# A change to a kernel

A Trainium2 kernel in Tile. Each change is traced through the code before it is run; then its result is given, and at the end why.

## The inputs

From the reference program:

~~~python
D_MODEL = 1024
BATCH = 1
SEQ = 1024
DEPTH = 1
HEAD_DIM = 64
N_HEADS = D_MODEL // HEAD_DIM
N_KV_HEADS = N_HEADS // 4
ATTN_WIDTH = N_HEADS * HEAD_DIM
KV_WIDTH = N_KV_HEADS * HEAD_DIM
WINDOW = 128
BLOCK = 128
ROT_DIM = HEAD_DIM // 4
ROPE_THETA = 500000.0
RNN_WIDTH = D_MODEL
RNN_BLOCK_WIDTH = 256
RNN_N_BLOCKS = RNN_WIDTH // RNN_BLOCK_WIDTH
LRU_C = 8.0
CONV_WIDTH = 4
NORM_EPS = 1e-6
SPLIT_SIZES = (ATTN_WIDTH, KV_WIDTH, KV_WIDTH, ATTN_WIDTH,
               RNN_WIDTH, RNN_WIDTH,
               D_MODEL, D_MODEL)
IN_WIDTH = sum(SPLIT_SIZES)
SPLIT_POINTS = tuple(int(v) for v in np.cumsum(SPLIT_SIZES)[:-1])
kernel_name = "hybrid_swa_sink_rglru_gated_block"
_drawn_inputs = setup_inputs
def setup_inputs(seed: int = 0) -> dict:
    key = jax.random.key(seed)
    ks = jax.random.split(key, 20)
    f32 = jnp.float32
    nrm = lambda k, shape, scale: jax.random.normal(k, shape, f32) * scale
    s = jax.nn.sigmoid(jnp.zeros(()))
    del s
    a_c = jax.random.uniform(ks[12], (DEPTH, RNN_WIDTH), f32, 0.9, 0.999)
    a_base = a_c ** (1.0 / LRU_C)
    lam = jnp.log(a_base) - jnp.log1p(-a_base)
    return {
        "x": nrm(ks[0], (BATCH, SEQ, D_MODEL), 1.0),
        "c": nrm(ks[1], (BATCH, D_MODEL), 1.0),
        "positions": jnp.broadcast_to(jnp.arange(SEQ, dtype=jnp.int32), (BATCH, SEQ)),
        "w_ada": nrm(ks[2], (DEPTH, D_MODEL, 3 * D_MODEL), 0.1 * D_MODEL ** -0.5),
        "b_ada": nrm(ks[3], (DEPTH, 3 * D_MODEL), 0.01),
        "norm_g": 1.0 + nrm(ks[4], (DEPTH, D_MODEL), 0.02),
        "w_in": nrm(ks[5], (DEPTH, D_MODEL, IN_WIDTH), D_MODEL ** -0.5),
        "attn_sinks": nrm(ks[6], (DEPTH, N_HEADS), 0.5),
        "conv_w": nrm(ks[7], (DEPTH, CONV_WIDTH, RNN_WIDTH), CONV_WIDTH ** -0.5),
        "conv_b": nrm(ks[8], (DEPTH, RNN_WIDTH), 0.01),
        "rg_wa": nrm(ks[9], (DEPTH, RNN_N_BLOCKS, RNN_BLOCK_WIDTH, RNN_BLOCK_WIDTH), RNN_BLOCK_WIDTH ** -0.5),
        "rg_ba": nrm(ks[10], (DEPTH, RNN_WIDTH), 0.01),
        "rg_wx": nrm(ks[11], (DEPTH, RNN_N_BLOCKS, RNN_BLOCK_WIDTH, RNN_BLOCK_WIDTH), RNN_BLOCK_WIDTH ** -0.5),
        "rg_bx": nrm(ks[13], (DEPTH, RNN_WIDTH), 0.01),
        "rg_lambda": lam,
        "w_attn_proj": nrm(ks[14], (DEPTH, ATTN_WIDTH, D_MODEL), ATTN_WIDTH ** -0.5),
        "w_rnn_proj": nrm(ks[15], (DEPTH, RNN_WIDTH, D_MODEL), RNN_WIDTH ** -0.5),
        "w_out": nrm(ks[16], (DEPTH, D_MODEL, D_MODEL), D_MODEL ** -0.5),
        "final_g": 1.0 + nrm(ks[17], (D_MODEL,), 0.02),
    }
def setup_inputs(seed=0):
    import zlib
    import numpy as np
    out = dict(_drawn_inputs(seed))
    spreads = {}
    factors = {'b_ada': 8.0,
     'norm_g': 8.0,
     'attn_sinks': 64.0,
     'conv_b': 200.0,
     'rg_wa': 64.0,
     'rg_ba': 64.0,
     'rg_wx': 5.856,
     'rg_bx': 200.0,
     'rg_lambda': 42.784,
     'w_attn_proj': 8.0,
     'final_g': 25.71}
    for name, (base, spread) in spreads.items():
        noise = np.random.default_rng([zlib.crc32(name.encode()), seed]).standard_normal(out[name].shape)
        drawn = base * np.exp(spread * noise) if base else spread * noise
        out[name] = __import__('jax').numpy.asarray(drawn.astype(out[name].dtype))
    for name, factor in factors.items():
        out[name] = (out[name] * factor).astype(out[name].dtype)
    return out
~~~

## The kernel

This version passes the check below. Parts that the changes do not touch are left out, as marked.

~~~python
import math
from contextlib import ExitStack, nullcontext
from itertools import chain
import numpy as np
import concourse.bass as bass
import concourse.tile as tile
from concourse import mybir
from concourse.masks import make_identity
from concourse._compat import with_exitstack
F32 = mybir.dt.float32
F32R = mybir.dt.float32r
U32 = mybir.dt.uint32
# ... lines 13 to 18 left out
P = 128
S = 1024
D = 1024
KC = 8
HALF = 512
# ... lines 24 to 28 left out
PK_BG, PK_BSH, PK_BSC, PK_NG, PK_CW, PK_CB, PK_BA, PK_BX, PK_LAM = (
# ... lines 30 to 39 left out
SL = [slice(0, HALF), slice(HALF, S)]
@with_exitstack
def tile_hybrid_block(ctx, tc, x, x_t, pk, rows, posr, posi, c_row, w_ss, w_gate, w_main, w_v,
                      w_g, w_ap, w_rp, w_out, out):
    nc = tc.nc
    V, A, G, T = nc.vector, nc.scalar, nc.gpsimd, nc.tensor
    def dma(dst, src, eng=nc.sync):
        dst, src = (a.bitcast(F32) if a.dtype == F32R else a for a in (dst, src))
        return eng.dma_start(dst, src)
# ... lines 49 to 52 left out
    def pool(st, name, bufs=1, **kw):
        return st.enter_context(tc.tile_pool(name=name, bufs=bufs, reuse_waits="tile", **kw))
    const = ctx.enter_context(tc.tile_pool(name="const", bufs=1))
# ... lines 56 to 58 left out
    wp = w_ctx.enter_context(tc.tile_pool(name="wp", bufs=1, side="right"))
    pb_ctx = ExitStack()
    pb = pb_ctx.enter_context(tc.tile_pool(name="pb", bufs=1, space=PSUM, side="right"))
    bk = [pb.tile([P, HALF], F32, name=f"bk{i}")[:] for i in range(4)]
# ... lines 63 to 65 left out
    ident = const.tile([P, P], F32, name="ident")
    rbig = const.tile([P, S], BF16, name="rbig")
    gate_bc = const.tile([P, 2, HALF], F32, name="gate_bc")
# ... lines 69 to 71 left out
    def load_half(src):
        t = wp.tile([P, HALF], F32, tag="r", name="r", bufs=6)
        dma(t[:] if len(src.shape) == 2 else t[:].rearrange("p (a t) -> p a t", a=2), src)
        return t[:]
    def slot():
        return (wp.tile([P, HALF], F32R, tag="wh", name="wh", bufs=5),
                wp.tile([P, HALF], F32R, tag="wl", name="wl", bufs=5))
    def cast(dst, src, scale=1.0):
        if scale == 1.0:
            A.copy(dst[0][:], src)
        else:
            A.activation(dst[0][:], src, AF.Copy, scale=scale)
    def rest(dst, src, scale=1.0):
        if scale == 1.0:
            V.tensor_tensor(out=dst[1][:], in0=src, in1=f32(dst[0][:]), op=ALU.subtract)
        else:
            V.scalar_tensor_tensor(out=dst[1][:], in0=src, scalar=scale, in1=f32(dst[0][:]),
                                   op0=ALU.mult, op1=ALU.subtract)
    def split(dst, src, scale=1.0):
        cast(dst, src, scale)
        rest(dst, src, scale)
        return dst
    def load_w(src, scale=1.0):
        t = [load_half(src[:, SL[i]]) for i in range(2)]
        return [split(slot(), t[i], scale) for i in range(2)]
# ... lines 97 to 111 left out
    wq_d = [tc.dram_tile([P, 7, HALF], F32, name=f"wq_d{c}") for c in range(4)]
# ... lines 113 to 119 left out
    for kc in range(KC):
        for lst, nm in ((hh, "hh"), (hl, "hl")):
            if kc < 4:
                a = hba.tile([P, HALF], F32R, name=f"{nm}a{kc}")
                b = b12.tile([P, HALF], F32R, name=f"{nm}b{kc}")
# ... lines 125 to 134 left out
    def mm_k(ps, w, kc, terms="hl", xh=hh, xl=hl, first=0, last=KC - 1):
# ... lines 136 to 141 left out
        for ww, xx in prods:
            for hf in range(2):
                mm = T.matmul(ps[hf], ww, xx[kc][hf],
# ... lines 145 to 152 left out
    order.enter_context(tc.manual_schedule(engines={ET.PE, ET.Activation, ET.DVE, ET.Pool,
                                                    ET.SP}))
    starts = []
    with ExitStack() as st:
        sp = pool(st, "start", side="right")
        first = [tuple(sp.tile([P, HALF], F32R, name=f"{n}0{i}") for n in ("wh", "wl"))
# ... lines 159 to 197 left out
        make_identity(nc, ident)
# ... lines 199 to 202 left out
        for hf in range(2):
            T.matmul(bk[2 + hf], one[0:1, :], c_row_t[:, SL[hf]], start=True, stop=True)
            A.copy(c_bc[:, SL[hf]], bk[2 + hf])
        def warm(n):
            for _ in range(n):
                T.transpose(bk[2][:, 0:P], one[:], ident[:])
        warm(40)
        def modulate(kc, a):
# ... lines 211 to 218 left out
            elif a:
                A.activation(gsc[:, kc:kc + 1], mods[:, 8 + kc:9 + kc], AF.Identity,
                             scale=pcol(PK_NG, kc), bias=pcol(PK_NG, kc))
        def tiny(name, n=64):
            return sp.tile([P, n], F32, name=name)
        def square(i):
            junk = sp.tile([P, D], BF16, tag="junk", name="junk")
            A.activation(junk[:], xt[i], AF.Square, accum_out=rr[:, i:i + 1])
# ... lines 227 to 231 left out
        def angles():
# ... lines 233 to 262 left out
            cons = [_split_const(u) for _, u in pieces]
            def weighted(name, which):
                t = tiny(name)
                for i, (piece, unit) in enumerate(pieces):
# ... lines 267 to 308 left out
        def table():
            A.activation(csn[:, 0:2, :].rearrange("p a t -> p (a t)"), trf, AF.Sin)
            G.tensor_scalar(out=csn[:, 2, :], in0=csn[:, 1, :], scalar1=-1.0, scalar2=None,
                            op0=ALU.mult)
            for a in range(3):
                dma(cs_d[a * 8:(a + 1) * 8, :].rearrange("f (b t) -> (f b) t", b=16),
                    csn[:, a, :], G)
            dma(cs4_d, cs_d.unsqueeze(1).to_broadcast([24, 4, S]), G)
        def root_of(hf):
            r1 = rr[:, 4 * hf:4 * hf + 4]
            A.activation(r1, r1, AF.Sqrt, scale=1.0 / D, bias=eps[:])
# ... lines 320 to 322 left out
        def scale(i, eng):
            o, r1 = xt[i][:, 0:2 * P], rr[:, i:i + 1]
            if eng is A:
                A.activation(o, o, AF.Copy, scale=r1)
# ... lines 327 to 329 left out
        def turn(kc, hf):
            for j in range(4):
                T.transpose(raw[kc][:, j * P:(j + 1) * P],
                            xt[4 * hf + j][:, kc * P:(kc + 1) * P], ident[:])
        def spread(hf, ps):
            for j in range(4):
                T.transpose(ps[:, j * P:(j + 1) * P],
                            rr[:, 4 * hf + j:4 * hf + j + 1].to_broadcast([P, P]), ident[:])
            A.copy(r_bc[:, SL[hf]], ps)
        def norm(kc):
            V.tensor_tensor(out=xT[kc][:], in0=xT[kc][:], in1=r_bc[:], op=ALU.mult)
        def high(kc, hf):
            A.activation(hh[kc][hf], xT[kc][:, SL[hf]] if kc else raw[0], AF.Identity,
                         scale=gsc[:, kc:kc + 1], bias=mods[:, kc:kc + 1])
        def affine(kc, hf=None):
            dst = xT[kc][:] if hf is None else xT[kc][:, SL[hf]]
            A.activation(dst, dst if hf is None else raw[0], AF.Identity,
                         scale=gsc[:, kc:kc + 1], bias=mods[:, kc:kc + 1])
        def low(kc, hfs=(0, 1)):
# ... lines 349 to 352 left out
        def cast_w(i, h):
            W0[i, h] = first[i] if h else slot()
# ... lines 355 to 361 left out
        def some(n):
            for _ in zip(range(n), steps):
                pass
        def terms_of(kc, hf, accs, terms):
            for i in accs:
                w, ps = starts[i]
                h_, l_ = w[kc // 4]
                cs = slice(kc % 4 * P, (kc % 4 + 1) * P)
                for ww, xs in ((h_, hh), (l_, hh), (h_, hl)):
                    if (xs is hl) == (terms == "l"):
                        T.matmul(ps[hf], ww[:, cs], xs[kc][hf],
                                 start=(kc == 0 and ww is h_ and xs is hh), stop=False)
        some(16)
        square(0)
# ... lines 376 to 379 left out
        square(2)
        some(99)
        square(3)
        root_of(0)
        invert(0)
        for i in range(4):
            scale(i, V)
# ... lines 387 to 401 left out
        A.copy(xT[1][:, SL[0]], raw[1])
        terms_of(0, 0, range(4), "h")
        def unread(n):
            for _ in range(n):
                T.matmul(raw[0], starts[0][0][0][0][:, 0:P], hh[0][0], start=True, stop=True)
        unread(6)
        square(4)
# ... lines 409 to 413 left out
        square(7)
        root_of(1)
        invert(1)
        for i in range(4, 8):
            scale(i, V if i < 6 else A)
# ... lines 419 to 424 left out
        A.copy(xT[1][:, SL[1]], raw[1])
# ... lines 426 to 438 left out
        for kc in range(1, KC):
# ... lines 440 to 443 left out
            else:
                affine(kc)
                for hf in range(2):
                    A.copy(hh[kc][hf], xT[kc][:, SL[hf]])
# ... lines 448 to 483 left out
            if kc in (5, 6, 7):
                for i in ((0,), (1,), (2, 3))[kc - 5]:
                    wv.append(slot())
# ... lines 487 to 500 left out
        V.tensor_tensor(out=b11, in0=b11, in1=b12_, op=ALU.subtract)
        V.tensor_tensor(out=b12_, in0=b12_, in1=b22, op=ALU.subtract)
        V.tensor_tensor(out=b22, in0=b22, in1=b11, op=ALU.add)
        V.tensor_tensor(out=b21, in0=b21, in1=b22, op=ALU.subtract)
    def operand(t):
        A.copy(nh[t][:], xT[t][:])
    def operand_low(t):
        nl[t] = hx.tile([P, S], F32R, tag="X", name="nl")
        V.tensor_tensor(out=nl[t][:], in0=xT[t][:], in1=f32(nh[t][:]), op=ALU.subtract)
# ... lines 510 to 517 left out
    G.memset(ctab[64:128, :], 1.0)
    W["mle"] = const.tile([P, 64], U32, name="mle")
    mf = rpp.tile([P, HALF], F32, tag="rh", name="mf", bufs=2)[:, :P]
    G.memset(mf[:, 0:64], 1.0)
    for e in range(2):
        o = mf[64 * e:64 * e + 64, 0:64]
        G.affine_select(out=o, in_=o, pattern=[[-1, 64]], compare_op=ALU.is_ge, fill=0.0, base=0,
                        channel_multiplier=1)
    G.tensor_copy(W["mle"][:], mf[:, 0:64])
    zero = rpp.tile([P, HALF], F32, tag="rl", name="zero", bufs=2)
    G.memset(zero[:, :2 * P], 0.0)
    for b in range(2):
        dma(ctab[b * 32:(b + 1) * 32, :], cs4_d[0:8].rearrange("f j t -> (f j) t"), G)
    dma(stab[0:32, :], cs4_d[16:24].rearrange("f j t -> (f j) t"), G)
    dma(stab[32:64, :], cs4_d[8:16].rearrange("f j t -> (f j) t"), G)
    for g in range(NG):
        dma(vs_d[g][:, 0:2, :], zero[0:64, :2 * P].rearrange("p (i c) -> p i c", i=2), G)
    def blk(w=HALF):
        return stp.tile([P, HALF], F32, tag="c", name="c", bufs=5)[:, :w]
    def rope_a(src, th, dst):
        t = {}
        def f1():
            t["sw"], t["ra"] = blk(), blk()
            V.tensor_tensor(out=t["ra"], in0=src(), in1=ctab[:, SL[th]], op=ALU.mult)
            A.copy(t["sw"][0:32, :], src()[32:64, :])
            A.copy(t["sw"][32:64, :], src()[0:32, :])
# ... lines 544 to 547 left out
        return [("AD", 1.16, 0.69, f1), ("D", 0, 1.38, f2)] + rope_b(
            lambda: t["ra"], th, dst, 0)
    def rope_b(src, th, dst, r0=P):
        t = {}
        def f1():
            t["h"] = rpp.tile([P, HALF], F32R, tag="rh", name="rhi", bufs=2)
            A.copy(t["h"][:], src())
        def f2():
            t["l"] = rpp.tile([P, HALF], F32R, tag="rl", name="rlo", bufs=2)
            V.tensor_tensor(out=t["l"][:], in0=src(), in1=f32(t["h"][:]), op=ALU.subtract)
            for n_, r in ("h", r0), ("l", r0 + 2 * P):
                if len(dst.shape) == 2:
                    dma(dst[r:r + P, SL[th]], t[n_][:])
                else:
                    dma(dst[8 * th:8 * th + 8, r:r + P, :].rearrange("x p q -> p x q"),
                        t[n_][:].rearrange("p (x q) -> p x q", q=64), G)
# ... lines 564 to 575 left out
    waiting = [], [], []
    def background(d):
        for n, todo in enumerate(waiting * 3):
# ... lines 579 to 588 left out
    def slots(d):
        t = []
        def f():
            t.append(W["slot"])
            return W["slot"] >= t[0] + d
        return f
    def at_slot(t, *steps):
        for i, st_ in enumerate(steps):
            for one in st_ if isinstance(st_, list) else [st_]:
                fixed.setdefault(t + i, []).append(one)
    def ahead(t, *steps):
        for i, st_ in enumerate(steps):
            fixed.setdefault(t + i, [])[:0] = st_ if isinstance(st_, list) else [st_]
    SLOT, GATE = 2.75, 5.5
    ROOMY = (59, 63), (117, 124)
    def product(ps, w, b, first=True):
        h, l = w
        for kc in range(4):
            c = slice(kc * P, (kc + 1) * P)
            for i, (ww, xx_) in enumerate(((h, 0), (l, 0), (h, 1))):
                W["pe"] = T.matmul(ps, ww[:, c], b[kc][xx_],
                                   start=(first and kc == 0 and i == 0),
                                   stop=(kc == 3 and i == 2), skip_group_check=not first)
    class Pair:
        def __init__(self, c, sinks, scale=1.0):
            self.c, self.sinks, self.scale = c, sinks, scale
        def place(self, s, par, last, put_):
            b1, b2, b3 = bk[0], bk[1 + par], bk[3]
            R, O, sc = {}, {}, self.scale
            self.ops, self.banks = O, (b1, b2, b3, bk[2 - par])
# ... lines 619 to 622 left out
            def tsum(dst, a, b, op):
                def f():
                    R[dst] = wp.tile([P, HALF], F32, tag="ws", name="ws", bufs=3)[:]
                    V.tensor_tensor(out=R[dst], in0=R[a], in1=R[b], op=op)
                return "D", 0, 0.69, f
            def hi(n):
                def f1():
                    O[n] = slot()
# ... lines 631 to 634 left out
            SUB, ADD = ALU.subtract, ALU.add
            at_slot(s - 6, [load("A11"), load("A21")], load("A22"), load("A12"))
            put_(s - 2, [hi("A11"), tsum("S1", "A21", "A22", ADD)],
# ... lines 638 to 644 left out
            def keep(n, src):
                def f():
                    T_[n] = stp.tile([P, HALF], F32, tag=n, name=n)
                    A.copy(T_[n][:], src)
                return "A", 0.58, 0, f
            at_slot(s + 1, ("A", 0.58, 0, lambda: A.copy(b1, b2)))
            at_slot(s + 2, keep("p5", b3))
            at_slot(s + 4, keep("u2", b2))
            at_slot(s + 5, *self.sinks["C11"](lambda: b1))
# ... lines 654 to 664 left out
            if last:
                def add():
                    V.tensor_tensor(out=T_["u2"][:], in0=T_["u2"][:], in1=self.banks[3], op=ADD)
                (_, _, _, last_tanh), = self.sinks["C21"](lambda: T_["u2"][:])
# ... lines 669 to 678 left out
    def store(dst, src):
        if "att" in W:
            behind.append(lambda: dma(dst, src))
        else:
            dma(dst, src)
# ... lines 684 to 686 left out
    def tanh_sinks(dst, silu):
        def steps(j, th):
            def sink(s):
                t = {}
                def f1():
                    t["t"] = blk()
                    A.activation(t["t"], s(), AF.Tanh, scale=0.5)
                    if not silu:
                        tail.append(lambda: dma(dst[j][:, SL[th]], t["t"], G))
                        if "att" not in W:
                            tail.pop()()
                def f2():
                    V.scalar_tensor_tensor(out=t["t"], in0=t["t"], scalar=1.0, in1=s(),
                                           op0=ALU.add, op1=ALU.mult)
                    store(dst[j][:, SL[th]], t["t"])
# ... lines 702 to 708 left out
    def place(pairs):
        for i, p in enumerate(pairs):
            p.place(7 * i, (i + len(pairs) + 1) % 2, i == len(pairs) - 1,
                    ahead if i and pairs[i - 1] in Q else next_ if i else at_slot)
    def run(pairs, extra):
        n = len(pairs)
        for t in range(-6, 7 * n + 14):
# ... lines 716 to 728 left out
            W["slot"] = t
# ... lines 730 to 745 left out
    def xr_sinks(hb):
# ... lines 747 to 753 left out
        def copy(ic):
            return lambda s: [("A", 0.58, 0, lambda: A.copy(row(ic)[:, SL[0]], s()))]
        def half(ic):
            return lambda: row(ic)[:, SL[1]]
        def conv(ic):
            def add(s):
                c, t = 2 * hb + ic, {}
                x_ = xr[ic]
                def base():
                    t["xc"] = W["rn"].tile([P, S], F32, tag="xc", name="xc", bufs=2)
                    A.activation(t["xc"][:], x_[:], AF.Identity,
                                 scale=pcol(PK_CW + 24, c), bias=pcol(PK_CB, c))
# ... lines 766 to 770 left out
                def hi():
                    t["h"] = W["rn"].tile([P, S], F32R, tag="xa", name="xch", bufs=2)
                    A.copy(t["h"][:], t["xc"][:])
# ... lines 774 to 792 left out
        first = copy(0)
        other = copy(1)
# ... lines 795 to 798 left out
    def gate_weights(hb, oc):
# ... lines 800 to 802 left out
        def f1():
            t["w"] = slot()
# ... lines 805 to 818 left out
    def start_gates(hb):
# ... lines 820 to 823 left out
        if hb < 3:
            one, two = [], [asks[-1]]
            for todo, steps_ in ((one, c0), (two, c1)):
                for i, step in enumerate(steps_):
# ... lines 828 to 840 left out
    def extra():
        if not gq or Load.pe < max(W.get((n_, *gq[0]), d_) for n_, d_ in (
                ("ready", 1e9), ("free", 0.0))):
            return 0.0
        hb, oc = gq.pop(0)
        wh, wl = W["gw", hb, oc]
        res = []
        for which in range(2):
            ps = psm.tile([P, 1024], F32, tag="main", name="pgate")
            for ic in range(2):
                h_, l_ = W["xc", hb, ic][:2]
                c0 = which * 256 + ic * P
                for i, (ww, xx_) in enumerate(((wh, h_), (wl, h_), (wh, l_))):
                    for hf in range(2):
                        W["pe"] = T.matmul(ps[:, SL[hf]], ww[:, c0:c0 + P], xx_[:, SL[hf]],
                                           start=(ic == 0 and i == 0),
                                           stop=(ic == 1 and i == 2))
            res.append(ps)
        W["g", (hb, oc)] = res
        if (hb, oc) == (3, 1):
            for c in (KC - 2, KC - 1):
                W["gg", c] = W["rn"].tile([P, S], F32, tag="xcl", name="gg", bufs=2)
                dma(W["gg", c][:], sgr_d[c])
        return GATE
    def after_gates(hb, oc):
        c, t = 2 * hb + oc, {}
        def tl(n, tag=None, dt=F32):
            late = c == KC - 1 and n in ("rz", "it")
            t[n] = (W["rn"] if late else gate_pool()).tile(
                [P, S], dt, tag="xa" if late else tag or n, name=n, bufs=2 if late else 1)
            return t[n][:]
        def a1():
            A.activation(tl("rz"), W["g", (hb, oc)][0][:], AF.Sigmoid, bias=pcol(PK_BA, c))
        def a2():
            A.activation(tl("it"), W["g", (hb, oc)][1][:], AF.Sigmoid, bias=pcol(PK_BX, c))
        def d1():
            V.scalar_tensor_tensor(out=t["rz"][:], in0=t["rz"][:], scalar=pcol(PK_BSH, c),
                                   in1=rbig[:], op0=ALU.mult, op1=ALU.max)
        def d2():
            V.tensor_tensor(out=t["it"][:], in0=t["it"][:], in1=W["xc", hb, oc][2][:],
                            op=ALU.mult)
            W["used", c] = Load.dve
        def a3():
            A.activation(tl("th"), t["rz"][:], AF.Tanh)
        def a4():
            A.activation(tl("av"), t["rz"][:], AF.Exp, scale=-1.0)
        def a5():
            A.activation(t["rz"][:], t["av"][:], AF.Square)
        def d3():
            V.scalar_tensor_tensor(out=t["th"][:], in0=t["rz"][:], scalar=1.0, in1=t["th"][:],
                                   op0=ALU.add, op1=ALU.mult)
        def a6():
            A.activation(t["th"][:], t["th"][:], AF.Sqrt, scale=2.0 ** 20)
            A.activation(pcol(PK_BG, 0), pcol(PK_BG, 0), AF.Sigmoid)
        def d4():
            V.scalar_tensor_tensor(out=t["it"][:], in0=t["th"][:], scalar=2.0 ** -10,
                                   in1=t["it"][:], op0=ALU.mult, op1=ALU.mult)
            if hb < 3:
                dma(tl("gg", "th"), sgr_d[c])
            else:
                t["gg"] = W["gg", c]
        def d5():
            V.tensor_tensor_scan(out=t["rz"][:], data0=t["av"][:], data1=t["it"][:],
                                 initial=0.0, op0=ALU.mult, op1=ALU.add)
        def d6():
            if hb < 3:
                V.tensor_tensor(out=t["rz"][:], in0=t["rz"][:], in1=t["gg"][:], op=ALU.mult)
                return
            for i in range(2):
                V.tensor_tensor(out=wq[2 * oc + i][:].rearrange("p a t -> p (a t)"),
                                in0=t["rz"][:, SL[i]], in1=t["gg"][:, SL[i]], op=ALU.mult)
        def a7():
            A.copy(tl("yh", "av", F32R), t["rz"][:])
            dma(yh_d[c], t["yh"][:])
        def d7():
            V.tensor_tensor(out=tl("yl", "it", F32R), in0=t["rz"][:], in1=f32(t["yh"][:]),
                            op=ALU.subtract)
            dma(yl_d[c], t["yl"][:])
# ... lines 919 to 925 stand in the diff
        gm = pool(gm_ctx, "gm", side="right")
        t = {}
        def load(c):
            t[c] = gm.tile([P, D], F32, tag="stage", name="wg", bufs=2)
            dma(t[c][:], w_gate[c * P:(c + 1) * P, :])
        def row():
            for i in range(2):
                t[KC, i] = wq[i][:].rearrange("p a t -> p (a t)").bitcast(I32)
                dma(t[KC, i], posi[:, SL[i]].to_broadcast([P, HALF]))
        def start():
            t["c"] = gm.tile([P, D], F32, name="cb")
            dma(t["c"][:], c_row.to_broadcast([P, D]))
            load(0)
            load(1)
        def step(c):
            if c == KC:
                for i in range(2):
                    V.tensor_scalar(out=rbig[:, SL[i]], in0=t[c, i], scalar1=0.0, scalar2=200.0,
                                    op0=ALU.is_equal, op1=ALU.mult)
            else:
                V.scalar_tensor_tensor(out=t[c][:], in0=t[c][:], scalar=0.25, in1=t["c"][:],
                                       op0=ALU.mult, op1=ALU.mult,
                                       accum_out=gate_bc[:, 0, c:c + 1])
        def out_row():
            col = gate_bc[:, 0, 0:KC]
            V.scalar_tensor_tensor(out=col, in0=pk_t[:, PK_BG:PK_BG + KC], scalar=0.25, in1=col,
                                   op0=ALU.mult, op1=ALU.add)
            dma(gate_d.rearrange("o (p c) -> p (o c)", c=KC), col)
            W["gate"] = True
        def spare(base):
            return pk_t[:, base:base + 8]
        lam = pk_t[:, PK_LAM:PK_LAM + 8]
        def lam_a():
            u = spare(PK_BSC)
            A.activation(u, lam, AF.Abs)
            A.activation(u, u, AF.Exp, scale=-1.0)
        def lam_0():
            u, w = spare(PK_BSC), spare(PK_NG)
            V.tensor_scalar(out=w, in0=u, scalar1=2.0, scalar2=None, op0=ALU.add)
            V.reciprocal(w, w)
            V.tensor_tensor(out=w, in0=w, in1=u, op=ALU.mult)
            V.tensor_tensor(out=u, in0=w, in1=w, op=ALU.mult)
            V.memset(spare(PK_BSH), 1.0 / 19.0)
        def lam_j(j):
            p_ = spare(PK_BSH)
            V.tensor_tensor(out=p_, in0=p_, in1=spare(PK_BSC), op=ALU.mult)
            V.tensor_scalar(out=p_, in0=p_, scalar1=1.0 / (2 * j + 1), scalar2=None, op0=ALU.add)
        def lam_1():
            p_, w = spare(PK_BSH), spare(PK_NG)
            V.tensor_tensor(out=p_, in0=p_, in1=w, op=ALU.mult)
            V.tensor_scalar(out=w, in0=lam, scalar1=-8.0, scalar2=0.0, op0=ALU.mult, op1=ALU.max)
            V.scalar_tensor_tensor(out=p_, in0=p_, scalar=16.0, in1=w, op0=ALU.mult,
                                   op1=ALU.add)
        waiting[2].extend([slots(4), [("S", 0, 0, start)], slots(3)])
        todo = [[("A", 1.5, 0, lam_a)], [("D", 0, 1.0, lam_0)]]
        todo += [[("D", 0, 1.05, lambda j=j: [lam_j(j - i) for i in range(3)])]
                 for j in (8, 5, 2)]
        todo += [[("D", 0, 0.6, lam_1)]]
        for c in range(KC + 1):
            waiting[2].append([("D", 0, 1.28, lambda c=c: step(c))])
            if c + 2 <= KC:
                waiting[2].extend([slots(1), [("S", 0, 0, lambda c=c: load(c + 2) if c + 2 < KC
                                               else None)]])
            if c == 1:
                waiting[2].append([("S", 0, 0, row)])
            waiting[2].extend(todo[c:c + 1] or [slots(1)])
        waiting[2].extend([[("D", 0, 0.1, out_row)], slots(6),
                           [("S", 0, 0, lambda: dma(
                               gate_bc[:].rearrange("p a t -> p (a t)"),
                               gate_d.to_broadcast([P, D])))]])
        for kc in range(4):
            for q in range(2):
                if (kc, q) == (1, 1):
                    waiting[2].append(lambda: False)
                waiting[2].extend(out_weights(kc, slice(q * 256, q * 256 + 256)))
    def idle():
        t = W["slot"]
        return (t < 80 and (not waiting[0] or waiting[0][0] in asks)) or (
            any(a <= t < b for a, b in ROOMY) and Load.dve <= Load.pe + 3.6)
    def out_weights(kc, cols):
# ... lines 1006 to 1008 left out
        TT, SUB = V.tensor_tensor, ALU.subtract
        def load():
            for t, k in ((t1, kc), (t2, kc + 4)):
                dma(t[:], w_out[k * P:(k + 1) * P, :].rearrange(
                    "p (a t) -> p a t", a=2)[:, :, cols], nc.sync if "att" in W else G)
        def gated():
            for t in (t1, t2):
                TT(out=t[:], in0=t[:], in1=gate_bc[:, :, cols], op=ALU.mult)
            dma(wq_d[kc][:, 0, cols], b11, G)
            dma(wq_d[kc][:, 3:5, cols], t2[:], G)
        def one():
            TT(out=nt1, in0=b11, in1=b12, op=SUB)
            TT(out=nt3, in0=b12, in1=b22, op=SUB)
            dma(wq_d[kc][:, 1:3, cols], t3[:], G)
        def two():
            TT(out=t2_, in0=b22, in1=nt1, op=ALU.add)
            TT(out=nt4, in0=b21, in1=t2_, op=SUB)
            dma(wq_d[kc][:, 5:7, cols], t4[:], G)
        return [[("S", 0, 0, load)], slots(2), idle, [("D", 0, 1.38, gated)], idle,
                [("D", 0, 0.84, one)], idle, [("D", 0, 0.84, two)], slots(1)]
    def v_prep(g):
# ... lines 1030 to 1039 left out
        def f2():
            for n_ in ("vs", "dv"):
                t[n_] = vpp.tile([P, 8, P], F32R, tag=n_, name=n_)
            A.copy(t["vs"][:, :, 0:64], t["v"][:])
            A.copy(t["dv"][:, :, 0:64], t["d"][:])
        def f3():
            for n_, d_, dst in (("v", "vs", vs_d), ("d", "dv", dv_d)):
                V.tensor_tensor(out=t[d_][:, :, 64:128], in0=t[n_][:],
                                in1=f32(t[d_][:, :, 0:64]), op=ALU.subtract)
                for b in range(2):
                    dma(dst[g][:, 2 + b:18:2, :], t[d_][64 * b:64 * b + 64], G)
# ... lines 1051 to 1054 left out
    at = psx = None
    U, twice = {}, {}
    def open_attn():
# ... lines 1058 to 1060 left out
        at = pool(at_ctx, "at", side="right")
# ... lines 1062 to 1067 left out
        for e in range(2):
            r = slice(64 * e, 64 * e + 64)
            G.tensor_copy(W["sink"][r, :], all_[r].rearrange("p (x e) -> p x e", e=2)[:, :, e])
        fill_sink()
    def load_k(m):
# ... lines 1073 to 1078 left out
        if m > 1:
            twice.setdefault(2 * m - 2, []).append(
                lambda: G.tensor_copy(ks[64:128, :, lo:], ks[0:64, :, lo:]))
# ... lines 1082 to 1093 left out
    def load_v(m):
# ... lines 1095 to 1097 left out
        a, b = slice(0, 64), slice(64, 128)
        e = G if m < 2 else nc.sync
        dma(vb[a], vs_d[g][:, i0:i0 + 4, :], e)
        dma(vd[a], dv_d[g][:, i0 + 2:i0 + 6, :], e)
        if m < 2:
            dma(vb[b], vs_d[g][:, i0 + 1:i0 + 5, :], G)
            dma(vd[b], dv_d[g][:, i0 + 2:i0 + 6, :], G)
        else:
            dma(vb[b, 3, :], vs_d[g][:, i0 + 4, :], e)
            twice.setdefault(2 * m + 1, []).extend([
                lambda: G.tensor_copy(vb[b, 0:3, :], vb[a, 1:4, :]),
                lambda: G.tensor_copy(vd[b], vd[a])])
        U["v", m] = vb, vd
    def sink(u):
# ... lines 1112 to 1114 left out
        def fill():
            if u % 8 == 0:
                G.memset(px[:, :, 0:64], -1e30)
                G.memset(px[:, 0:2, 64:P], -1e30)
            G.tensor_copy(px[:].rearrange("p (h a) k -> p h a k", h=2)[:, :, :, P],
                          gs.unsqueeze(1).to_broadcast([P, 2, 2]))
        return fill
    def scores(u):
# ... lines 1123 to 1126 left out
        for j in range(4):
# ... lines 1128 to 1131 left out
            for b in range(2):
                W["pe"] = T.matmul(s_ps[:, j, first:192], w, ks[:, b, t0 + first:t0 + 192],
# ... lines 1134 to 1138 left out
    def maxima_a(u):
        s_ps, px, sm = U["s", u]
        if u % 8:
            A.copy(px[:, :, 0:P], s_ps[:, :, 0:P])
        else:
            A.copy(px[:, 2:4, 64:P], s_ps[:, 2:4, 64:P])
# ... lines 1145 to 1148 left out
        V.tensor_reduce(out=sm[:, 0, :], in_=px[:], axis=AX.X, op=ALU.max, negate=True)
# ... lines 1150 to 1158 left out
        V.tensor_tensor(out=p, in0=p, in1=den.unsqueeze(2).to_broadcast([P, 4, P]),
                        op=ALU.mult)
    def transposed(u):
        px = U.pop(("s", u))[1]
        pt = psx.tile([P, 4, P], F32, tag="t", name="pt")
        for j in range(4):
            W["pe"] = T.transpose(pt[:, j, :], px[:, j, 0:P], ident[:])
        U["t", u] = [pt]
    def split_a(u):
        phc = at.tile([P, 4, P], F32R, tag="phc", name="phc")
        A.copy(phc[:], U["t", u][0][:])
# ... lines 1170 to 1173 left out
        V.tensor_tensor(out=plc[:], in0=pt[:], in1=f32(phc[:]), op=ALU.subtract)
        U["m", u] = phc, plc
    def masks(u):
        pieces = U["m", u]
        cm = at.tile([P, 4, P], F32R, tag="cm", name="cm")
        for i, s_ in enumerate(pieces):
            G.affine_select(out=cm[64 * i:64 * i + 64].rearrange("p g (e q) -> p (g e) q", e=2),
# ... lines 1181 to 1184 left out
    def values(u):
# ... lines 1186 to 1190 left out
        for i, (b, m, h) in enumerate(prods):
            js = slice(2 * h, 2 * h + 2)
            W["pe"] = T.matmul(pv[:, js, :], b[:, u % 2 * 2 + h, :], m[:, js, :],
                               start=(i == 0), stop=(i >= len(prods) - 2),
                               skip_group_check=True)
        U["pv", u] = [pv[:].rearrange("p (h a) (e q) -> p a e h q", h=2, e=2)]
    def join_a(u):
# ... lines 1198 to 1200 left out
        A.copy(obv[0:64], pvv[64:128, :, 0])
        A.copy(obv[64:128], pvv[0:64, :, 1])
# ... lines 1203 to 1212 left out
        V.tensor_tensor(out=yo[0:64], in0=pvv[0:64, :, 0], in1=obv[0:64], op=ALU.add)
        V.tensor_tensor(out=yo[64:128], in0=pvv[64:128, :, 1], in1=obv[64:128], op=ALU.add)
# ... lines 1215 to 1221 left out
    def prep_r(e, i):
        def f1():
            O[e, i] = slot()
# ... lines 1225 to 1233 left out
    def y_direct(c):
        j = 2 * (c - 6)
        yh[c], yl[c] = [[t[j + i][0] for i in range(2)] for t in (hh, hl)]
        for i in range(2):
            src = wq[j + i][:].rearrange("p a t -> p (a t)")
            later_a.append(lambda i=i, src=src: A.copy(yh[c][i], src))
# ... lines 1240 to 1252 left out
    def rp_steps():
# ... lines 1254 to 1261 left out
        def finish(c):
            def f():
                flush()
                t = W["tout"].tile([P, S], F32, tag="rp", name="rp32")
                A.copy(t[:], rp_acc[c % 2][:])
# ... lines 1267 to 1273 left out
        for i, (c, k) in enumerate(seq):
# ... lines 1275 to 1295 left out
    def a_alloc():
        for g in range(NG):
            for lst, nm in ((AH, "ah"), (AL, "al")):
                if lst is AL and g == 3:
                    t = [W["hpool"].tile([P, HALF], F32R, name="al6", bufs=1)]
                    t += [wp.tile([P, HALF], F32R, tag="ws", name="al7", bufs=3)
# ... lines 1302 to 1311 left out
    def a_prep(m):
# ... lines 1313 to 1317 left out
        def f2():
            if not AH:
                a_alloc()
            A.copy(U["ah", g][:, :, t0:t0 + 256], y[:])
        def f3():
# ... lines 1323 to 1326 left out
            else:
                for a in range(2):
                    o = AL[g][a][t0 // HALF][:, t0 % HALF:t0 % HALF + 256]
# ... lines 1330 to 1341 left out
    def v_product(ps, th):
        for kc, i in [(kc, i) for j in range(2) for kc in range(KC) for i in (j, j + 2)]:
            o = ps[i // 2][:, (i % 2) * 256:(i % 2) * 256 + 256]
            ts_ = slice(i * P, (i + 1) * P)
            wh, wl = wv[kc // 2]
            cols = slice((kc % 2) * 256, (kc % 2) * 256 + 256)
            T.matmul(o, hh[kc][th][:, ts_], wh[:, cols], start=(kc == 0), stop=False)
            T.matmul(o, hh[kc][th][:, ts_], wl[:, cols], start=False, stop=False)
            T.matmul(o, hl[kc][th][:, ts_], wh[:, cols], start=False, stop=(kc == KC - 1))
    def v_store(ps, th):
        for i in range(2):
            vv = rpp.tile([P, HALF], F32, tag="rl" if th else "rh", name="vv", bufs=2)
            A.copy(vv[:], ps[i])
# ... lines 1355 to 1363 left out
    for hf in range(2):
        A.copy(kept[hf], starts[3][1][hf])
# ... lines 1366 to 1384 left out
    T.matmul(bk[0], hh[0][0][:, 0:P], hh[0][0], start=True, stop=True)
# ... lines 1386 to 1406 left out
    for _ in range(7 * (len(pairs) - N_ATT) - 4):
# ... lines 1408 to 1413 left out
    while W["slot"] < 7 * (len(pairs) - N_ATT) + 1:
# ... lines 1415 to 1418 left out
    def outs(n):
        for _ in range(min(n, len(rest_out))):
# ... lines 1421 to 1428 left out
    def fill():
        for _ in steps:
            yield
            if W["slot"] == s_last + 7:
                break
        for _ in steps:
# ... lines 1435 to 1439 left out
    left = 7 * len(pairs) - W["slot"] + 32
# ... lines 1441 to 1445 left out
    for u in range(32 + 3):
# ... lines 1447 to 1462 left out
        for _ in range(todo):
# ... lines 1464 to 1513 left out
    for _ in more:
# ... lines 1515 to 1529 left out
    mt, sr, ss, ps = ([None] * KC for _ in range(4))
    TT = V.tensor_tensor
    ADD, SUB, MUL = ALU.add, ALU.subtract, ALU.mult
    def ap_k(c, kcs):
        for kc in kcs:
# ... lines 1535 to 1545 left out
    def merge1(c):
        V.scalar_tensor_tensor(out=mt[c][:], in0=sr[c][:], scalar=1.0, in1=mt[c][:], op0=ADD,
                               op1=MUL)
    def merge2(c):
        V.scalar_tensor_tensor(out=ss[c][:], in0=ss[c][:], scalar=1.0, in1=ps[c][:], op0=ADD,
                               op1=MUL)
        TT(out=mt[c][:], in0=mt[c][:], in1=ss[c][:], op=ADD)
    def naturals(c):
        ths = range(1 if c < 4 else 2)
        for th in ths:
            A.copy(hh[c][th], mt[c][:, SL[th]])
# ... lines 1557 to 1559 left out
    def sums(kc):
        s2, ns3, ns4, s1 = [mt[kc + o][:, t] for o in (0, 4) for t in SL]
        TT(out=s1, in0=s1, in1=ns3, op=ADD)
# ... lines 1563 to 1566 left out
    def prep_sum(n, j):
# ... lines 1568 to 1570 left out
        for q in range(2):
            A.copy(t[:, 0, SL[q]], src[q])
# ... lines 1573 to 1579 left out
    def prep_right(n, src=None):
        kc = n % 4
        if src is None:
            src = wr[RT[n // 4]][:, kc, :]
        right_op[n] = split(slot(), src)
    first_w = []
    def load_b11():
        for kc in range(4):
            first_w.append(load_half(wq_d[kc][:, 0, :]))
    def load_wr(n):
        wr[n] = hpool.tile([P, 4, HALF], F32, tag="H", name="wr")
        for kc in range(4):
            dma(wr[n][:, kc, :], wq_d[kc][:, PART[n], :])
    x1, x2 = [], {}
# ... lines 1594 to 1620 left out
        if c + 1 < KC:
            for i in range(2):
                prep_r(KC + c + 1, i)
        if c < 6:
            outs(4)
        if c == 7:
            for n in (1, 2):
                prep_right(n, first_w[n])
        merge1(c)
        if c + 1 < KC:
            merge_loads(c + 1)
        merge2(c - 1)
        if c + 1 < KC:
            merge_load2(c + 1)
        naturals(c - 1)
        if c in (5, 6):
            sums(c - 5)
        if c > 5:
            n = 0 if c == 6 else 3
            prep_right(n, first_w[n])
        if c == 5:
            load_b11()
    load_wr("B21")
    load_wr("NT1")
    load_wr("B22")
    merge2(7)
    psy_ctx.close()
    psr_ctx.close()
    pso = pool(ctx, "pso", space=PSUM)
    bo = [pso.tile([P, HALF], F32, name=f"bo{i}")[:] for i in range(8)]
    b1, b2 = bo[:4], bo[4:]
    bank = [b2, b1, b1, b1, b2, b2, b2]
    fresh = {0, 2}
    def left_of(p, kc):
        n = PH[p]
        if n[0] == "A":
            c, th = kc + 4 * (n[2] == "2"), n[1] == "2"
            return hh[c][th], hl[c][th]
        return left_op[n, kc]
    def products(p, kc, i, dst=None, sl=slice(0, HALF), new=None):
        h, l = left_of(p, kc)
        wh_, wl_ = right_op[4 * p + kc]
        ts_ = slice(i * P, (i + 1) * P)
        new = p in fresh if new is None else new
        for j, (a, b) in enumerate(((h, wh_), (h, wl_), (l, wh_))):
            T.matmul(bank[p][i] if dst is None else dst, a[:, ts_], b[:][:, sl],
                     start=(new and kc == 0 and j == 0), stop=(kc == 3 and j == 2),
                     skip_group_check=not new)
    def add_x(dst, src, op):
        TT(out=dst, in0=dst, in1=src, op=op)
    jk = wp.tile([P, HALF], F32, tag="r", name="jk", bufs=6)
    def load_x2(i):
        rows_ = slice((4 + i) * P, (5 + i) * P)
        if i < 2:
            t = tpool.tile([P, D], F32, tag="gate" if i else "sr", name="xo", bufs=1)
            dma(t[:], x[rows_, :])
            x2[i] = t[:, SL[0]], t[:, SL[1]]
        else:
            x2[i] = [load_half(x[rows_, t]) for t in SL]
    def square(ap, acc, w=HALF):
        A.activation(jk[:, :w], ap, AF.Square, accum_out=acc)
    def small():
        return wp.tile([P, HALF], F32, tag="ws", name="fst", bufs=3)
    def guard(f, e, n=1):
        V.tensor_scalar(out=f[:, 0:n], in0=e, scalar1=1.0 / D, scalar2=EPS, op0=MUL, op1=ADD)
    def root(f):
        A.activation(f[:, 2:3], f[:, 1:2], AF.Sqrt, scale=1.0 / D, bias=f[:, 0:1])
        V.reciprocal(f[:, 3:4], f[:, 2:3])
    def roots1():
        e, l = pk_t[:, 0:4], pk_t[:, 4:8]
        TT(out=e, in0=e, in1=l, op=ADD)
        guard(pk_t, e, 4)
        A.activation(e, e, AF.Sqrt)
        V.reciprocal(e, e)
    def row1(i):
        a, b = [x1[i][:, t] for t in SL]
        A.activation(a, a, AF.Copy, scale=pcol(0, i))
# ... lines 1698 to 1711 stand in the diff
        p, kc = n // 4, n % 4
        for i in range(4):
            products(p, kc, i)
        if n == 0:
            naturals(7)
            for i in range(4):
                load_x1(i, "ss" if i > 1 else "xo", 2)
            fg_bc = W["tout"].tile([P, S], F32, tag="rp", name="fg_bc")
            dma(fg_bc[:], rows[0:1, 0:D].to_broadcast([P, D]))
        if n == 3:
            for i in range(4):
                A.copy(b1[i], b2[i])
        if n + 4 < 28:
            prep_right(n + 4)
        if n in (2, 4):
            sums(2 if n == 2 else 3)
        if n == 4:
            for i in (2, 3, 0):
                load_x2(i)
        if n == 5:
            load_x2(1)
        at = {5: ("S1", 0), 8: ("S1", 1), 9: ("NS4", 0), 10: ("NS4", 1), 12: ("S2", 0),
              14: ("S2", 1), 16: ("NS3", 0), 18: ("NS3", 1)}
        if n in at:
            prep_sum(*at[n])
        if n in (10, 12, 16):
            load_wr({10: "T2", 12: "NT3", 16: "NT4"}[n])
        if n == 7:
            for i in range(4):
                add_x(x1[i][:, SL[0]], b1[i], ADD)
            for i in range(4):
                square(x1[i][:, SL[0]], pcol(0, i))
        if n == 11:
            for i in range(4):
                add_x(x2[i][1], b1[i], SUB)
        if n == 15:
            for i in range(4):
                add_x(x1[i][:, SL[1]], b1[i], SUB)
        if n == 19:
            for i in range(4):
                add_x(x1[i][:, SL[1]], b2[i], ADD)
            for i in range(4):
                square(x1[i][:, SL[1]], pcol(4, i))
        if n in (13, 14):
            for i in (2 * n - 26, 2 * n - 25):
                TT(out=x1[i][:, SL[0]], in0=x1[i][:, SL[0]], in1=fg_bc[:, SL[0]], op=MUL)
        if n == 21:
            roots1()
        if n in (21, 22):
            for i in (2 * n - 42, 2 * n - 41):
                row1(i)
    for i in range(4):
        add_x(x2[i][1], b2[i], ADD)
    add_x(x2[3][0], b2[3], ADD)
    for i in range(4):
        square(x2[i][1], pcol(8, i))
# ... lines 1768 to 1779 stand in the diff
        for kc in range(4):
            products(6, kc, i)
        add_x(x2[i][0], b2[i], ADD)
        square(x2[i][0], f[:, 1:2])
        if i < 2:
            root(f)
            list(scale2(i, f))
    f = small()
    last_cut(0, f)
    root(fs[2])
    TT(out=f[:, 5:6], in0=f[:, 4:5], in1=pcol(8, 3), op=ADD)
    guard(f, f[:, 5:6])
    third = scale2(2, fs[2])
    next(third)
# ... lines 1794 to 1800 stand in the diff
    cols = []
    r1 = list(range(0, 32))
    r2 = list(range(32, 64))
    def quad(base):
        for rr in (r1, r2):
            cols.extend(base + 64 * j + d for d in rr for j in range(4))
    quad(1024)
    for g in range(4):
        quad(256 * g)
    cols.extend(range(1536, 1536 + 5 * 1024))
    return np.array(cols)
def _chunks(w):
    k, n = w.shape
    return np.ascontiguousarray(
        w.reshape(k // 128, 128, n // 128, 128).transpose(2, 1, 0, 3).reshape(n // 128, 128, k))
def _pc(v):
    return np.asarray(v).reshape(-1, 128).T
def arrange(inputs):
    i = {k: np.asarray(v) for k, v in inputs.items()}
    w_in = i["w_in"][0]
    w_ada = i["w_ada"][0]
    b_ada = i["b_ada"][0]
    cw = i["conv_w"][0]
    a = {}
    a["x"] = np.ascontiguousarray(i["x"][0])
    a["x_t"] = np.ascontiguousarray(i["x"][0].T)
    a["pk"] = np.ascontiguousarray(np.concatenate(
        [b_ada[2048:].reshape(P, KC), _pc(b_ada[:1024]), _pc(b_ada[1024:2048]), _pc(i["norm_g"][0])]
        + [_pc(cw[k]) for k in range(4)]
        + [_pc(i["conv_b"][0]), _pc(i["rg_ba"][0]), _pc(i["rg_bx"][0]), _pc(i["rg_lambda"][0])],
        axis=1))
    a["rows"] = np.concatenate([i["final_g"], i["attn_sinks"][0]])[None, :]
    pos = i["positions"][0]
    f = (np.float32(THETA) ** (-np.arange(0, ROT, 2, dtype=np.float32) / np.float32(ROT)))
    posr = np.broadcast_to(pos.reshape(1, 16, 64), (8, 16, 64)).reshape(128, 64)
    a["posr"] = np.concatenate([np.ascontiguousarray(posr).view(np.float32),
                                np.repeat(f.astype(np.float32), 16)[:, None]], axis=1)
    a["posi"] = np.ascontiguousarray(pos[None, :])
    a["c_row"] = np.ascontiguousarray(i["c"])
    a["w_ss"] = np.ascontiguousarray(
        np.concatenate([w_ada[:, :2048], b_ada[None, :2048]]).T)
    a["w_gate"] = np.ascontiguousarray(
        w_ada[:, 2048:].T.reshape(P, KC, D).transpose(1, 0, 2).reshape(D, D))
    a["w_main"] = _chunks(w_in[:, _main_cols()])
    a["w_v"] = np.ascontiguousarray(
        w_in[:, 1280:1536].reshape(2, 4, 128, 256).transpose(0, 2, 1, 3).reshape(2, 128, 1024))
    wg = np.stack([i["rg_wa"][0], i["rg_wx"][0]], axis=1)
    a["w_g"] = np.ascontiguousarray(
        wg.reshape(4, 2, 2, 128, 2, 128).transpose(0, 4, 3, 1, 2, 5).reshape(8, 128, 512))
    a["w_ap"] = _chunks(i["w_attn_proj"][0])
    a["w_rp"] = _chunks(i["w_rnn_proj"][0])
    a["w_out"] = np.ascontiguousarray(i["w_out"][0])
    return a
def kernel(**inputs):
    import concourse.bacc as bacc
    from concourse.bass_utils import run_bass_kernel_spmd
    arrays = arrange(inputs)
    nc = bacc.Bacc("TRN2", target_bir_lowering=False, num_devices=1,
                   dynamic_dma_scratch_size=4096)
    args = [nc.dram_tensor(n, a.shape, mybir.dt.from_np(a.dtype), kind="ExternalInput").ap()
            for n, a in arrays.items()]
    o = nc.dram_tensor("out", (S, D), F32, kind="ExternalOutput").ap()
    with tile.TileContext(nc, schedule_with_timeline_sim=True) as tc:
        tile_hybrid_block(tc, *args, o)
    r = run_bass_kernel_spmd(nc, [arrays], core_ids=[0])
    return np.asarray(r.results[0]["out"]).reshape(1, S, D)
~~~

## The check

Each version is built for the chip and then run in the instruction-level simulator with its race detector on. The run must end, and the outputs must be finite and agree with the reference within bounds. A version can fail by a data race, a semaphore race, a deadlock, NaN or inf, wrong values, a read of memory that it has not written, or a refusal by the build. The simulator fills memory that was never written with NaN and refuses most reads of bytes that still belong to an earlier tile. Tile gives a tile its slot at its first write; tiles of one tag take their slots in the order in which the code first writes them, while other ready work may be reordered; a deadlock over slots is found when the kernel is built. The race detector takes semaphore waits and drains, with what follows from them, as order. Queue order serves between TensorE's matmuls and transposes, except in the row-tile case below; on another engine it does not order a compute instruction's write after an earlier compute instruction's read, whatever the distance. It also counts as data races, when nothing orders them, two engines on one PSUM bank and 32-partition quadrant, reads included; two matmuls from different row tiles of one tiling mode into one bank and quadrant; and two Pool instructions in which different Q7 cores both read or both write the same 16 partitions, the cores being counted from each operand's start partition. A wait on an engine's compute instruction covers its earlier compute instructions. Most reads of SBUF or PSUM bytes last written under another tensor's name are refused, padding included.

## Change 1, to the kernel above

~~~diff
--- before.py
+++ after.py
@@ -919,7 +919,7 @@
         return [[[("A", 2.4, 0, a1)]], [[("A", 1.11, 0, a2), ("D", 0, 1.28, d1)]],
                 [[("A", 2.35, 0, a3)], [("D", 0, 1.22, d2)]],
                 [[("A", 1.06, 0, a4), ("A", 1.06, 0, a5)]], [[("D", 0, 1.22, d3)]],
-                [[("A", 2.35, 0, a6)]], [[("D", 0, 1.22, d4)], [("D", 0, 2.29, d5)]],
+                [[("A", 3.6, 0, a6)]], [[("D", 0, 1.22, d4)], [("D", 0, 2.29, d5)]],
                 [[("D", 0, 1.22, d6)]]] + ([[], []] if hb == 3 else [
                     [[("A", 1.05, 0, a7)]], [[("D", 0, 1.22, d7)]]])
     def gate_row():
@@ -1698,14 +1698,14 @@
         V.scalar_tensor_tensor(out=b, in0=b, scalar=pcol(0, i), in1=fg_bc[:, SL[1]], op0=MUL,
                                op1=MUL)
         dma(out[i * P:(i + 1) * P, :], x1[i][:])
-    def scale2(i, f, eng=nc.sync):
+    def scale2(i, f):
         a, b = x2[i]
         A.activation(b, b, AF.Copy, scale=f[:, 3:4])
         yield
         V.scalar_tensor_tensor(out=a, in0=a, scalar=f[:, 3:4], in1=fg_bc[:, SL[0]], op0=MUL,
                                op1=MUL)
         t = (4 + i) * P
-        dma(out[t:t + P, SL[1]], b, eng)
+        dma(out[t:t + P, SL[1]], b)
         dma(out[t:t + P, SL[0]], a)
         yield
     for n in range(24):
@@ -1768,12 +1768,33 @@
         gate_fg = x2[i][1]
         G.tensor_tensor(out=gate_fg, in0=gate_fg, in1=fg_bc[:, SL[1]], op=MUL)
     fs = [small() for _ in range(3)]
+    QR = [slice(256 * h, 256 * h + 256) for h in range(2)]
+    rest_x = slot()
+    one_r = wp.tile([P, HALF], F32R, tag="r", name="one_r", bufs=6)
+    A.copy(one_r[:, 0:P], ident[:])
+    split([t[:, 0:256] for t in rest_x], x2[3][0][:, QR[1]])
     def last_cut(h, f):
-        sl = slice(256 * h, 256 * h + 256)
+        dst = b1[2 + h][:, 0:256]
+        if h:
+            for i in range(2):
+                T.matmul(dst, one_r[:, 0:P], rest_x[i][:, 0:256], start=(i == 0), stop=False,
+                         skip_group_check=True)
         for kc in range(4):
-            products(6, kc, 3, b1[2 + h][:, 0:256], sl, True)
-        add_x(x2[3][0][:, sl], b1[2 + h][:, 0:256], ADD)
-        square(x2[3][0][:, sl], f[:, 1:2] if h else f[:, 4:5], 256)
+            products(6, kc, 3, dst, QR[h], not h)
+        if h:
+            square(dst, f[:, 1:2], 256)
+        else:
+            add_x(x2[3][0][:, QR[0]], dst, ADD)
+            square(x2[3][0][:, QR[0]], f[:, 4:5], 256)
+    def scale_last(f):
+        a, b = x2[3]
+        rows_ = slice(7 * P, 8 * P)
+        for h, engines in enumerate(((nc.sync, G), (A, nc.sync))):
+            A.activation(b[:, QR[h]], b[:, QR[h]], AF.Copy, scale=f[:, 3:4])
+            V.scalar_tensor_tensor(out=a[:, QR[h]], in0=b1[3][:, 0:256] if h else a[:, QR[0]],
+                                   scalar=f[:, 3:4], in1=fg_bc[:, QR[h]], op0=MUL, op1=MUL)
+            for t, o, eng in ((b, HALF, engines[0]), (a, 0, engines[1])):
+                dma(out[rows_, o + 256 * h:o + 256 * h + 256], t[:, QR[h]], eng)
     for i in range(3):
         f = fs[i]
         guard(f, pcol(8, i))
@@ -1794,7 +1815,7 @@
     last_cut(1, f)
     next(third)
     root(f)
-    list(scale2(3, f, A))
+    scale_last(f)
     w_ctx.close()
     order.close()
 def _main_cols():
~~~

### Trace

1. Hunks.
- Hunk 1: the cost number of step `a6` goes from 2.35 to 3.6. It touches no buffer directly, only the load accounting that places steps.
- Hunk 2: `scale2` loses `eng`; its store of `b` goes on the SP queue.
- Hunk 3: adds `QR`, `rest_x = slot()` (tags "wh", "wl", 5 slots each), `one_r` (tag "r", 6 slots, F32R), a copy of `ident`, and a split of `x2[3][0][:, 256:512]`. `last_cut(1)` seeds bank `b1[3]` through two identity matmuls. New `scale_last` works in 256-column pieces, with DMAs on SP, Pool and ACT.
- Hunk 4: `scale2(3, f, A)` becomes `scale_last(f)`.

2. Hunk 1. The tuple holds an ACT cost and a DVE cost; `a6` itself is unchanged. `extra` compares `Load.pe` with the stored "ready" and "free" times, and `idle` compares `Load.dve` with `Load.pe`, so background steps can shift by a slot. The code that consumes the ACT cost is left out. Data dependencies come from the tile accesses in whatever order the steps are traced, and the steps of `after_gates` keep their list order. A shifted order could produce a slot cycle; the printed lines show none.

3. Hunk 2. Earlier calls for i = 0, 1, 2 already used the default `nc.sync`. The one caller that passed `A` is the line removed in hunk 4.

4. Who holds tag "r" when `one_r` is first written? Six slots.
- `load_b11` takes four (`first_w[0..3]`). The printed readers are `prep_right(n, first_w[n])` for n = 0 (c = 6) and n = 1, 2, 3 (c = 7), before the `n` loop, so they are released early.
- `jk` takes one at its first write (n = 7) and holds it to the last `square`.
- At n = 4, `for i in (2, 3, 0): load_x2(i)` gives i = 2 and 3 the branch `[load_half(x[rows_, t]) for t in SL]`: four tiles, alive until their output stores.
- Live count in the tail: 4 + 1 = 5. `one_r` is the sixth.
- `prep_right` in the loop reads `wr`, tag "H"; `load_x1` is called with tags "ss" and "xo". Nothing printed after this point asks for "r" again.

Six live tiles fit six slots. A pool that rotated strictly would put `one_r` six allocations behind: x2[2]a, x2[2]b, x2[3]a, x2[3]b, jk, and before them a `first_w` tile, which is dead. Either way the slot is free. F32R and F32 are both 4 bytes, so 2 KiB per slot is unchanged.

5. Tags "wh" and "wl", five slots each. `if n + 4 < 28: prep_right(n + 4)` makes `right_op[24..27]` at n = 20, 21, 22, 23. These four are read by `products(6, kc, ...)` until the end. At n = 20 the live set is 20..23 plus the new 24: five. At n = 23 it is 23..26 plus 27. After `products(5, 3, i)` at n = 23, `right_op[23]` has no reader left. `rest_x` takes the fifth slot and waits only for those matmuls, which are traced earlier and need nothing later. No cycle forms.

6. The split: is the addend complete and unchanged? `cast` does `A.copy(dst[0][:], src)` and `rest` subtracts; all three operands are [128, 256], SBUF, starting at partition 0. Writes to `x2[3][0]`: the load at n = 4, then `add_x(x2[3][0], b2[3], ADD)` just after the loop. The loop `for i in range(3)` touches only `x2[0..2][0]`. So columns 256:512 hold the same value the old `add_x` started from. `last_cut(0)` writes only `QR[0]`. Only columns 0:256 of `rest_x` are written, and the matmuls read `rest_x[i][:, 0:256]`. Likewise `one_r[:, 0:P]` is written and `one_r[:, 0:P]` is read. `ident` lives in `const`, written by `make_identity` at the start.

7. Accumulation in `b1[3][:, 0:256]`, which is `bo[3]`. The Trainium skill, page "PSUM — Partial Sum Buffer", states that a first-flagged matmul clears the written-bits of the whole bank over the quadrants it writes, and recommends an identity matmul with that flag for a non-zero seed.
- i = 0: `start=True`, overwrites columns 0:256 with the high part on 128 partitions.
- i = 1: adds the low part.
- `products(6, kc, 3, dst, QR[1], False)`: `new = False` is not None, so it stays False. `start` is False for all 12 matmuls, and `stop` comes at kc = 3, j = 2, with `skip_group_check=True`.

Does another start clear these bits in between? `last_cut(0)` starts in `b1[2]`, another bank; phase 6 for i < 3 goes to `b2[i]`. The last earlier reader of `b1[3]` is the subtraction at n = 15, a tracked access on the same tile. The result is x + product, as before. Ones and zeros survive the F32R copy exactly; high plus low is the same two-part form used for the operands in `products`. Both matmul operands are F32R with K = 128, so no row tiles are mixed.

8. Readers of the bank. `square(dst, f[:, 1:2], 256)` is an ACT read of PSUM with output `jk[:, :256]` in SBUF. In `scale_last`, h = 1, DVE reads `b1[3][:, 0:256]`. Could ACT and DVE meet on bank 3? The DVE instruction needs `f[:, 3:4]`, from `V.reciprocal`, from the ACT `Sqrt`, which reads `f[:, 1:2]` written by that `square`. The chain of waits orders the two reads. The DVE instruction has one PSUM tensor input, the allowed number; `fg_bc` and the pointer scalar are SBUF at partition 0.

9. Norm sum. `f[:, 4:5]` is the square sum of columns 0:256; `f[:, 5:6]` adds `pcol(8, 3)`; `guard` makes `f[:, 0:1]`; `root` computes sqrt(`f[:, 1:2]`/D + `f[:, 0:1]`). Column 1 now comes from PSUM, with the same numbers.

10. `scale_last` indices. `b` already carries `fg_bc[:, SL[1]]` from the Pool multiply.
- h = 0: `b[:, 0:256]` goes to out columns 512:768 on SP; `a[:, 0:256]`, times `fg_bc[:, 0:256]`, to 0:256 on Pool.
- h = 1: `b[:, 256:512]` goes to 768:1024 on ACT; `b1[3][:, 0:256]`, times `fg_bc[:, 256:512]`, goes into `a[:, 256:512]` and from there to 256:512 on SP.

Rows 896:1024 are covered once, in four disjoint pieces. The DVE write to `a[:, QR[1]]` follows the ACT cast's read of those bytes; the cast feeds the matmul, and so the chain of step 8. Both sides of each DMA are F32, and every source is SBUF.

11. Weighing. Both slot counts land exactly on their limits, 6 of 6 and 5 of 5, without exceeding them. A deadlock would need a further live tile in omitted lines or an order shifted by hunk 1; neither is shown. The riskiest new access is the start-less accumulation into `b1[3]`, closed by `start=(i == 0)` on the identity matmul. The forecast is that the version passes.

Verdict before the run: it passes the check (chance of passing: 80 in 100).

### Result

The version passed the check.

## Why change 1 passed

A near version deadlocked:

~~~text
DeadlockException: Deadlock detected!
Tile wh_8917 (needed by I-8922, InstTensorCopy from kernel.py::81) is waiting for a slot of tag 'wh' (without tag= or offset=, a tile's tag is its name) of pool 'wp' (bufs=5); all of that tag's slots are held by wh_8833, wh_8849, wh_8875, wh_8897, wh_8919.
If the tiles on a line above must be live at the same time, raise bufs= for their tag or give some of them another tag.
  line 1882, in kernel: with tile.TileContext(nc, schedule_with_timeline_sim=True) as tc:
~~~

From that version to this one:

~~~diff
--- before.py
+++ after.py
@@ -1770,5 +1770,6 @@
     fs = [small() for _ in range(3)]
     QR = [slice(256 * h, 256 * h + 256) for h in range(2)]
-    rest_x, (one_r, _) = slot(), slot()
+    rest_x = slot()
+    one_r = wp.tile([P, HALF], F32R, tag="r", name="one_r", bufs=6)
     A.copy(one_r[:, 0:P], ident[:])
     split([t[:, 0:256] for t in rest_x], x2[3][0][:, QR[1]])
@@ -1777,5 +1778,6 @@
         if h:
             for i in range(2):
-                T.matmul(dst, one_r[:, 0:P], rest_x[i][:, 0:256], start=(i == 0), stop=False)
+                T.matmul(dst, one_r[:, 0:P], rest_x[i][:, 0:256], start=(i == 0), stop=False,
+                         skip_group_check=True)
         for kc in range(4):
             products(6, kc, 3, dst, QR[h], not h)
~~~

The tightest place is the slot count of pool 'wp' in the tail. Tag "wh" has `bufs=5`. `prep_right(n + 4)` leaves `right_op[24..27]` live until the matmuls of `last_cut(1, f)` finish, which takes four slots. `rest_x = slot()` takes the fifth, freed after `products(5, 3, i)`. No sixth exists.

The near version had `rest_x, (one_r, _) = slot(), slot()`, which made `one_r` a sixth "wh" tile. The message shows it: wh_8917 waits for tag 'wh' while five tiles hold all slots. Line 81 is `A.copy(dst[0][:], src)` in `cast`, so the waiting tile is the high part of `rest_x`. `one_r` comes from the second `slot()` call and is written first, which fits the holder wh_8919. The four others are likely `right_op[24..27]`. Every holder is released only by matmuls of `last_cut(1, f)`, and those need `rest_x`. The rule comes from the message and the code: tiles of one tag that are live together cannot outnumber `bufs`. The build found the cycle, so no program reached a chip.

The line `one_r = wp.tile([P, HALF], F32R, tag="r", name="one_r", bufs=6)` keeps it right. Tag "r" then holds the four halves of `x2[2]` and `x2[3]`, plus `jk`: five, and `one_r` is the sixth of six.

The other difference, `skip_group_check=True`, takes no slot and has no part in the deadlock. `start=(i == 0)` seeds the bank; the Trainium skill, "PSUM — Partial Sum Buffer", recommends such an identity matmul for a non-zero seed.

The trace in hindsight. Steps 4 and 5 decided it: 6 of 6 for tag "r", 5 of 5 for "wh" and "wl".

Step 4 says "before them a `first_w` tile" to end a list of six behind `one_r`. In first-write order, x2[2]a, x2[2]b, x2[3]a, x2[3]b and `jk` are five back, and among the printed lines `first_w[3]` is the sixth, so the count stands. Step 6 is too narrow where it says that the loop `for i in range(3)` touches only `x2[0..2][0]`: `scale2` there also scales `x2[0][1]` and `x2[1][1]`. Neither is part of `x2[3]`, so its conclusion holds.

Step 2 rested on left-out lines that consume the cost number. Steps 4 and 5 assumed that omitted lines hold no further live tile of these tags. The pass settles both doubts for this build. Step 7's claim that F32R keeps ones and zeros exact had no skill page behind it; the values agreed in the simulator.

To carry over. When a change adds tiles to a shared tag near the end of a kernel, list every tile of that tag whose last access, read or write, depends on the new tile, and compare the count, new tiles included, with `bufs`.
